# A change to a kernel

A Trainium2 kernel in raw Bass. Each change is traced through the code before it is run; then its result is given, and at the end why.

## The inputs

From the reference program:

~~~python
D_MODEL = 1024
BATCH = 1
SEQ = 256
DEPTH = 2
N_MIXERS = 2
N_HEADS = 16
HEAD_DIM = D_MODEL // N_HEADS
BLOCK_Q = 128
POOL_WINDOWS = (2, 4, 8, 16)
N_POOL_GROUPS = len(POOL_WINDOWS)
POOL_GROUP = D_MODEL // N_POOL_GROUPS
D_FF = 2816
PLE_DIM = 256
EPS = 1e-6
CHUNK = 64
Q_BLOCK = 128
ROPE_THETA = 10000.0
LN_EPS = 1e-5
RMS_EPS = 1e-6
DN_ALPHA = (2 * DEPTH) ** 0.25
DN_BETA = (8 * DEPTH) ** -0.25
N_MLA = (DEPTH + 1) // 2
N_DSA = DEPTH // 2
MLA_HEADS = 8
MLA_NOPE = 128
MLA_ROPE = 64
MLA_V = 128
MLA_Q_RANK = 384
MLA_KV_RANK = 256
MLA_IN = MLA_Q_RANK + MLA_KV_RANK + MLA_ROPE
DSA_HEADS = 8
DSA_HEAD_DIM = D_MODEL // DSA_HEADS
IDX_HEADS = 8
IDX_DIM = 64
DSA_TOPK_MAX = 256
DSA_HD = DSA_HEADS * DSA_HEAD_DIM
DSA_IN = 3 * DSA_HD + IDX_HEADS * IDX_DIM + IDX_DIM + IDX_HEADS
PEER_HEADS = 8
PEER_NKEYS = 128
PEER_EXPERTS = PEER_NKEYS * PEER_NKEYS
PEER_QDIM = 256
PEER_TOPK = 16
PEER_TOK_BLOCK = 128
_drawn_inputs = setup_inputs
def setup_inputs(seed=0):
    out = dict(first_inputs(seed))
    for name, value in second_inputs(seed + 1).items():
        if name != "x":
            out[name + "_2"] = value
    return out
def setup_inputs(seed=0):
    import zlib
    import numpy as np
    out = dict(_drawn_inputs(seed))
    spreads = {}
    factors = {'q_norm': 3.008,
     'k_norm': 3.19,
     'norm_ple': 3.528,
     'mla_q_norm_2': 8.0,
     'mla_kv_norm_2': 8.0}
    for name, (base, spread) in spreads.items():
        noise = np.random.default_rng([zlib.crc32(name.encode()), seed]).standard_normal(out[name].shape)
        drawn = base * np.exp(spread * noise) if base else spread * noise
        out[name] = __import__('jax').numpy.asarray(drawn.astype(out[name].dtype))
    for name, factor in factors.items():
        out[name] = (out[name] * factor).astype(out[name].dtype)
    return out
~~~

## The kernel

This version passes the check below. Parts that the changes do not touch are left out, as marked.

~~~python
import numpy as np
from contextlib import ExitStack, contextmanager
import concourse.bass as bass
from concourse import mybir
F32 = mybir.dt.float32
F32R = mybir.dt.float32r
U32 = mybir.dt.uint32
ALU = mybir.AluOpType
ACT = mybir.ActivationFunctionType
AX_X = mybir.AxisListType.X
P = 128
D = 1024
T = 256
TB = T // P
KD = D // P
DEPTH = 2
D_FF = 2816
FC = D_FF // P
# ... lines 19 to 23 left out
H2 = 8
IDX = 64
KEEP = min(256, T // 4)
NK = 128
K16 = 16
UNIT = 1024
RAW, SPLIT = 6, 4
# ... lines 31 to 33 left out
TAKEN = -3e38
# ... lines 35 to 37 left out
IDENT, IOTA, HALF, ONE, QG, KG, G_MLA = 0, 128, 256, 257, 258, 259, 260
G_NORM = 265
G_LN = G_NORM + 8 * KD
N_CONST = G_LN + 2 * DEPTH * 2 * KD
ARENA = NK * T
# ... lines 43 to 49 left out
M_C, M_QR, M_ROT, M_QRT, M_KRD, M_KRT, M_RA, M_RB, M_SM, M_PT, M_ROPE = (
    0, 2048, 3072, 10240, 11264, 11520, 12288, 13312, 16384, 19456, 27136)
S_I, S_IROT, S_IT, S_KID, S_KIT, S_RA, S_RB, S_SM, S_PT, S_QROT, S_KROT, S_IDX, S_ROPE, S_RELU, S_W, S_SEL = (
    12288, 13568, 10240, 11264, 11520, 14592, 16640, 18688, 21760, 24832, 18688, 26880, 27648, 30720,
    31488, 32256)
E_Q, E_SK, E_S = 0, 4096, 28672
X_P0, X_P1, X_CA, X_CB, X_I1, X_I2, X_G = 0, 256, 512, 768, 1024, 1280, 1536
STICK_COLS, ROPE_COLS = PAIR + 2 * P, 768
def unit_plan():
    ffn = 3 * FC
    plan = []
    for i in range(DEPTH):
        plan += [("ffn", ffn)]
        plan += [("qkv", 3 * KD), ("wo", KD)] if i == 0 else [("pool", KD), ("grp", 2)]
        plan += [("ffn", ffn), ("gate", KD), ("ple", 3)]
    plan += [("mla_in", KD), ("mla_qr", 2), ("mla_qn", 3), ("mla_kn", 2), ("mla_v", 2), ("mla_o", KD)]
    plan += [("peer_q", 16), ("down", NK), ("up", NK)]
    plan += [("dsa_in", 4 * KD), ("dsa_o", KD)]
    plan += [("peer_q", 16), ("down", NK), ("up", NK)]
    return plan
SPREAD = 8
PAIRS = 3
POOL_HOT, ACT_HOT = 2, 2
TOPK_STEPS = 14
# ... lines 74 to 79 stand in the diff
    def value(self, sem):
        v = self.at.get(sem.name, 0)
        return v if self.i is None else v + self.step.get(sem.name, 0) * self.i
    def after(self, sem, n=1):
        self.at[sem.name] = self.at.get(sem.name, 0) + n
        return self.value(sem)
    skip = after
    @contextmanager
    def loop(self, turns, steps):
        base = dict(self.at)
        self.step = {s.name: n for s, n in steps}
        with self.eng.Fori(0, turns) as i:
            self.i = i
            yield i
        for name in set(self.at) | set(self.step):
            grew = self.at.get(name, 0) - base.get(name, 0)
            assert grew == self.step.get(name, 0), (name, grew, self.step.get(name, 0))
            self.at[name] = base.get(name, 0) + grew * turns
        self.i, self.step = None, {}
def program(nc, stream, x_in_dram, consts, stickc, poolc, scalec, ropec, lnc, subkeys, out):
    with ExitStack() as ctx:
# ... lines 101 to 103 left out
        arena = ctx.enter_context(nc.sbuf_tensor("arena", [P, ARENA], F32))
# ... lines 105 to 114 left out
        def sb(name, shape, dt=F32):
            return ctx.enter_context(nc.sbuf_tensor(name, shape, dt))
        def sem(name):
            return ctx.enter_context(nc.semaphore(name))
# ... lines 119 to 123 left out
        stats = sb("stats", [P, 48])
        pad = sb("pad", [P, 2048])
        hot = sb("hot", [P, 4, T])
        rank = sb("rank", [P, 112])
        rank_u = sb("rank_u", [P, 80], U32)
        ps = ctx.enter_context(nc.psum_tensor("ps", [P, 8, 512], F32))
        landed = [sem(f"landed{s}") for s in range(RAW)]
        hi_done = sem("hi_done")
        lo_done = sem("lo_done")
        unit_used = sem("unit_used")
        x_in, consts_in, stick_in, pool_in, rope_in, ln_in, subkeys_in = (
            sem(n) for n in ("x_in", "consts_in", "stick_in", "pool_in", "rope_in", "ln_in", "subkeys_in"))
        act_step = sem("act_step")
        dve_step = sem("dve_step")
        pool_step = sem("pool_step")
        pool_past = sem("pool_past")
        x_ready = sem("x_ready")
# ... lines 141 to 147 left out
        act_ready = sem("act_ready")
        turned_kept = sem("turned_kept")
        acc_kept = sem("acc_kept")
        silu_done = sem("silu_done")
        h_ready = sem("h_ready")
        h_hi_ready = sem("h_hi_ready")
# ... lines 154 to 175 left out
        scores_done = sem("scores_done")
        work_kept = sem("work_kept")
        scores_taken = sem("scores_taken")
        best_ready = sem("best_ready")
        gates_exp = sem("gates_exp")
# ... lines 181 to 183 left out
        hot2_done = sem("hot2_done")
        hot3_done = sem("hot3_done")
        gates_done = sem("gates_done")
        gates_used = sem("gates_used")
# ... lines 188 to 193 stand in the diff
            return arena[:, at:at + n]
        def tok(at, n):
            return area(at, TB * n).rearrange("p (b n) -> p b n", b=TB)
        def blk(at, n, w=T):
            return area(at, n * w).rearrange("p (k t) -> p k t", k=n)
        def acc(s, n=D):
            return ps[:, 4 * s:4 * s + 4, :].rearrange("p (b h) c -> p b (h c)", b=TB)[:, :, 0:n]
        diag, sq = tok(A_XN, P), tok(A_SQ, D)
        xT = blk(A_XN, KD)
        q_tok, k_tok, v_tok = tok(A_Q, D), tok(A_K, D), tok(A_V, D)
        qT, kT = blk(A_QT, KD), blk(A_KT, KD)
        silu, prod = blk(A_FFN, 2), blk(A_FFN + 2 * T, 2)
        keep = arena[:, :].rearrange("p (c t) -> p c t", t=T)
        stay, logw = blk(A_STAY, HEADS, PAIR), blk(A_LOGW, HEADS, PAIR)
        sigma = tok(A_Q, D)
# ... lines 209 to 221 stand in the diff
            sp.wait_ge(x_ready, TB * (4 * DEPTH + 2 * DEPTH))
            sp.dma_start(out.rearrange("(b p) d -> p b d", b=TB), x[:, :, :]).then_inc(out_done, 16)
            sp.wait_ge(out_done, 16)
        @block.gpsimd
        def _(pool):
# ... lines 227 to 229 left out
            def power(src, dst, n):
                pool.wait_ge(var_ready, t.after(var_ready))
                pool.tensor_tensor(small[:, dst:dst + n], small[:, src:src + n],
                                   cst[:, HALF:HALF + 1].broadcast_to([P, n]), ALU.pow).then_inc(rstd_ready, 1)
            def norm():
                for b in range(TB):
# ... lines 236 to 241 stand in the diff
                for p in range(N_PAIRS):
                    pool.wait_ge(soft_done, t.after(soft_done))
                    pool.tensor_tensor(stay[:, 2 * p:2 * p + 2, :], soft[:, 2 * (p % 2):2 * (p % 2) + 2, :], m,
                                       ALU.mult).then_inc(stay_ready, 1)
                for p in range(N_PAIRS):
                    pool.wait_ge(w_exp, t.after(w_exp))
                    w = logw[:, 2 * p:2 * p + 2, :]
# ... lines 249 to 254 stand in the diff
                    pool.dma_start(area(A_STICKC, STICK_COLS), stickc).then_inc(stick_in, 16)
                else:
                    pool.dma_start(area(A_POOLC, 2048), poolc).then_inc(pool_in, 16)
                    pool.dma_start(area(A_SCALE, D), scalec).then_inc(pool_in, 16)
                if i == 0:
                    power(32, 64, 32)
                    power(32, 64, 32)
                    pool.wait_ge(stick_in, t.after(stick_in, 16))
# ... lines 263 to 268 stand in the diff
            for i in range(DEPTH):
                at = M_ROPE if i == 0 else S_ROPE
                pool.dma_start(area(at, ROPE_COLS), ropec).then_inc(rope_in, 16)
                pool.dma_start(pad[:, :], lnc[2 * i]).then_inc(ln_in, 16)
                if i == 0:
                    power(0, 16, 4)
# ... lines 275 to 280 stand in the diff
                    pool.tensor_copy(first, hot[:, 0, bass.ds(n * 4 * HOT, 4 * HOT)]).then_inc(pool_step, 1)
                    pool.wait_ge(pool_step, t.after(pool_step))
                    pool.sem_inc(pool_past, 1)
                def one_hots(s):
                    for j in range(POOL_HOT):
                        ins = pool.tensor_scalar(first_hot[:, s, j, :], iota, first[:, 4 * s + j:4 * s + j + 1],
                                                 None, ALU.is_equal)
# ... lines 288 to 305 left out
        def _(act):
            t = Tally(act, {unit_used.name: -SPLIT})
            units = [0]
            def step(ins):
                ins.then_inc(act_step, 1)
                act.wait_ge(act_step, t.after(act_step))
            def split(n=1):
                for _ in range(n):
                    u = units[0]
                    units[0] += 1
                    act.wait_ge(landed[u % RAW], t.after(landed[u % RAW], 16))
                    free = t.after(unit_used)
                    if u >= SPLIT:
                        act.wait_ge(unit_used, free)
                    act.activation(w_hi[:, u % SPLIT, :], raw[:, u % RAW, :], ACT.Copy).then_inc(hi_done, 1)
            def unit_steps(n):
                return [(landed[s], 16 * n // RAW) for s in range(RAW)] + [(unit_used, n)]
            def squares(pending=0, first=False):
                for b in range(TB):
# ... lines 325 to 328 left out
                    act.activation(sq[:, b, :], x[:, b, :], ACT.Square,
                                   accum_out=small[:, 8 + b:9 + b]).then_inc(stat_ready, 1)
# ... lines 331 to 352 left out
            def keep_turned(dst, banks, gain=1.0):
                for n, b in enumerate(banks):
                    act.wait_ge(turned, t.after(turned))
                    act.activation(dst[:, 512 * n:512 * n + 512], ps[:, b, :], ACT.Copy,
                                   scale=gain).then_inc(turned_kept, 1)
            def product_done():
                act.wait_ge(unit_used, t.value(unit_used))
# ... lines 360 to 364 left out
            def norm(g, pending=0, first=False):
                squares(pending, first)
                turned_high(G_NORM + KD * g)
            def ffn():
                def chunk(s, units_after=1):
                    act.wait_ge(unit_used, t.value(unit_used) + units_after)
                    act.activation(silu[:, s, :], ps[:, 4 + s, 0:T], ACT.Silu).then_inc(silu_done, 1)
                    split()
                    act.wait_ge(h_ready, t.after(h_ready))
                    act.activation(h_hi[:, s, :], prod[:, s, :], ACT.Copy).then_inc(h_hi_ready, 1)
                    split(2)
# ... lines 376 to 403 left out
            def attention(sm_at, pt_at):
                sm, pT = blk(sm_at, H2, PAIR), blk(pt_at, H2, PAIR)
                for n in range(H2 + 2):
                    if n < H2:
                        act.wait_ge(max_ready, t.after(max_ready))
                        for b, (lo, hi) in enumerate(((0, P), (P, PAIR))):
                            ins = act.activation(sm[:, n, lo:hi], sm[:, n, lo:hi], ACT.Exp,
                                                 bias=stats[:, 2 * n + b:2 * n + b + 1],
                                                 accum_out=stats[:, 16 + 2 * n + b:17 + 2 * n + b])
                        ins.then_inc(e_done, 1)
                    if 1 <= n <= H2:
                        act.wait_ge(p_turned, t.after(p_turned))
                        act.activation(pT[:, n - 1, :], ps[:, 4 + (n - 1) % 2, 0:PAIR], ACT.Copy).then_inc(p_kept, 1)
                    if n >= 2:
                        heads_high(n - 2, 6 + n % 2)
            def layer_norm():
                for b in range(TB):
                    act.wait_ge(mean_ready, t.after(mean_ready))
# ... lines 422 to 427 stand in the diff
                    split(SPLIT)
                    act.wait_ge(consts_in, 16)
                    turned_high(G_NORM)
                else:
                    norm(4 * i, 2)
# ... lines 433 to 457 left out
            for i in range(DEPTH):
# ... lines 459 to 462 left out
                if i == 0:
# ... lines 464 to 470 left out
                    for c, (lo, hi) in enumerate(((0, Q_RANK), (Q_RANK, Q_RANK + KV_RANK))):
                        for b in range(TB):
                            ins = act.activation(sq[:, b, lo:hi], c_tok[:, b, lo:hi], ACT.Square,
                                                 accum_out=small[:, 8 + 2 * c + b:9 + 2 * c + b])
# ... lines 475 to 502 left out
                else:
# ... lines 504 to 516 left out
                    act.activation(area(S_KIT, T), ps[:, 2, 0:T], ACT.Copy).then_inc(turned_kept, 1)
# ... lines 518 to 527 left out
                    keep_acc(v_tok, 1)
                    keep_turned(area(A_QT, 2048), range(4))
                    keep_turned(area(A_KT, 2048), range(4, 8))
                    attention(S_SM, S_PT)
# ... lines 532 to 537 stand in the diff
                    split()
                for r in range(8):
                    act.wait_ge(scores_done, t.after(scores_done))
                    act.activation(area(E_S + 512 * r, 512), ps[:, 4 + r % 4, :], ACT.Copy).then_inc(work_kept, 1)
                def activate(c, j):
                    act.wait_ge(unit_used, t.value(unit_used) + 1)
                    act.activation(keep[:, bass.ds(c, 1), :].rearrange("p a t -> p (a t)"),
                                   ps[:, 4 + j % 4, 0:T], ACT.Gelu).then_inc(work_kept, 1)
# ... lines 546 to 564 left out
                def distances(q, s):
                    for j in range(4 - ACT_HOT, 4):
                        ins = act.activation(near[:, 4 * s + j, :], iota, ACT.Abs,
                                             bias=hot[:, 1, bass.ds(q * 4 + j, 1)], scale=-1.0)
                    ins.then_inc(act_step, 1)
                def one_hots(q, s):
                    for j in range(4 - ACT_HOT, 4):
                        ins = act.activation(second_hot[:, s, j, :], near[:, 4 * s + j, :], ACT.Relu,
                                             bias=hot[:, 2, bass.ds(q * 4 + j, 1)],
                                             scale=hot[:, 3, bass.ds(q * 4 + j, 1)])
# ... lines 575 to 593 left out
                def chunk_high(c, j):
                    act.activation(act_hi[:, j, :], keep[:, bass.ds(c, 1), :].rearrange("p a t -> p (a t)"),
                                   ACT.Copy).then_inc(eh_hi, 1)
# ... lines 597 to 602 left out
                for j in range(NK % TURN - RING):
                    split()
                    chunk_high(NK - NK % TURN + RING + j, j % RING)
                split(RING)
                layer_norm()
        @block.vector
# ... lines 609 to 614 stand in the diff
            def split(n=1):
                for _ in range(n):
                    u = units[0]
                    units[0] += 1
                    dve.wait_ge(hi_done, t.after(hi_done))
                    dve.tensor_tensor(w_lo[:, u % RAW, :], raw[:, u % RAW, :],
                                      w_hi[:, u % SPLIT, :].bitcast(F32), ALU.subtract).then_inc(lo_done, 1)
            def product_done(pending=0):
                dve.wait_ge(unit_used, t.at[hi_done.name] + pending - SPLIT)
            def variance(b, at, eps):
                dve.wait_ge(stat_ready, t.after(stat_ready))
                dve.tensor_scalar(small[:, b:b + 1], small[:, at + b:at + b + 1], 1.0 / D, eps, ALU.mult,
                                  ALU.add).then_inc(var_ready, 1)
# ... lines 628 to 642 left out
            def turned_ln():
                for b in range(4):
                    dve.wait_ge(turned_hi, t.after(turned_hi))
                    dve.tensor_tensor(act_lo[:, 2 * b:2 * b + 2, :], xT[:, 2 * b:2 * b + 2, :],
                                      act_hi[:, 2 * b:2 * b + 2, :].bitcast(F32), ALU.subtract).then_inc(act_ready, 1)
            def norm(g, pending=0, late=0):
                for b in range(TB):
                    variance(b, 8, EPS)
                    if b == 0 and pending == 1:
                        split()
                    dve.wait_ge(rstd_ready, t.after(rstd_ready))
                    dve.tensor_scalar(diag[:, b, :], ident, small[:, 16 + b:17 + b], None,
                                      ALU.mult).then_inc(rows_ready, 1)
                    if b < pending and pending > 1:
                        split()
# ... lines 658 to 663 stand in the diff
                                      ALU.mult).then_inc(h_ready, 1)
                    split()
                    dve.wait_ge(h_hi_ready, t.after(h_hi_ready))
                    dve.tensor_tensor(h_lo[:, s, :], prod[:, s, :], h_hi[:, s, :].bitcast(F32),
# ... lines 668 to 676 stand in the diff
                    dve.scalar_tensor_tensor(x[:, b, :], acc(0)[:, b, :], 0.5, x[:, b, :], ALU.mult,
                                             ALU.add).then_inc(x_ready, 1)
            def head_norm(rows, scale, eps):
                dve.wait_ge(acc_kept, t.after(acc_kept))
                flat = rows.rearrange("p b n -> p (b n)")
# ... lines 682 to 685 left out
                dve.tensor_scalar(small[:, 32:64], small[:, 32:64], scale, eps, ALU.mult,
                                  ALU.add).then_inc(var_ready, 1)
# ... lines 688 to 733 left out
            def heads_of(at, h, d, row=None, off=0):
                row = row or h * d
                return tok(at, row)[:, :, off:off + h * d].rearrange("p b (h d) -> p b h d", h=h)
            def attention(sm_at, mask, scale):
                sm = blk(sm_at, H2, PAIR)
                parts = ((0, P), (P, PAIR))
                for n in range(H2 + 3):
# ... lines 741 to 750 left out
                    if 1 <= n <= H2:
                        m = n - 1
                        dve.wait_ge(e_done, t.after(e_done))
                        step(dve.reciprocal(stats[:, 32 + 2 * (m % 8):34 + 2 * (m % 8)], stats[:, 16 + 2 * m:18 + 2 * m]))
                        for b, (lo, hi) in enumerate(parts):
                            ins = dve.tensor_scalar(sm[:, m, lo:hi], sm[:, m, lo:hi],
                                                    stats[:, 32 + 2 * m + b:33 + 2 * m + b], None, ALU.mult)
# ... lines 758 to 765 stand in the diff
                    dve.tensor_scalar(small[:, 12 + b:13 + b], small[:, 8 + b:9 + b], -1.0 / D, None,
                                      ALU.mult).then_inc(mean_ready, 1)
# ... lines 768 to 774 stand in the diff
                                      ALU.add, ALU.mult).then_inc(rows_ready, 1)
            def finish_x():
                dve.wait_ge(ln_in, t.after(ln_in, 16))
                for b in range(TB):
                    xb = x[:, b, :]
                    step(dve.tensor_tensor(xb, xb, ln_g, ALU.mult))
                    dve.tensor_tensor(xb, xb, ln_b, ALU.add).then_inc(x_ready, 1)
# ... lines 782 to 816 left out
            for i in range(DEPTH):
# ... lines 818 to 857 left out
                else:
# ... lines 859 to 897 left out
                    rope(heads_of(S_KROT, H2, P), heads_of(A_K, H2, P), heads_of(S_RA, H2, P),
                         heads_of(S_RB, H2, P), wide, 64).then_inc(rows_ready, 1)
                    for n in range(KEEP // 8):
# ... lines 901 to 905 left out
                        step(dve.match_replace(work[:, P:PAIR], rank[:, 8:16], work[:, P:PAIR], TAKEN))
                    split(max(0, KD - KEEP // 8))
                    t.skip(acc_kept)
                    step(dve.tensor_scalar(sel, work, TAKEN / 2, NEG, ALU.is_gt, ALU.mult))
                    attention(S_SM, sel, P ** -0.5)
                split(KD - 1)
# ... lines 912 to 918 stand in the diff
                val, best, idx_f, ab_f = rank[:, 0:32], rank[:, 32:48], rank[:, 48:80], rank[:, 80:112]
                idx_u, pos, ab_u = rank_u[:, 0:32], rank_u[:, 32:48], rank_u[:, 48:80]
                grid = lambda a: a.rearrange("p (a b) -> p a b", a=K16)
                row16 = lambda a: a.unsqueeze(1).broadcast_to([P, K16, K16])
                col16 = lambda a: a.unsqueeze(2).broadcast_to([P, K16, K16])
                i16 = cst[:, IOTA:IOTA + K16]
                def take(n):
                    dve.tensor_copy(p0, arena[:, bass.ds(n * T + E_S, T)]).then_inc(scores_taken, 1)
                    dve.wait_ge(scores_taken, t.after(scores_taken))
                def first8(n):
                    for f in range(2):
                        ins = dve.max(val[:, 16 * f:16 * f + 8], p0[:, NK * f:NK * f + NK])
                    step(ins)
                def first8_at(n):
                    for f in range(2):
                        v, row = val[:, 16 * f:16 * f + 8], slice(NK * f, NK * f + NK)
                        dve.max_index(idx_u[:, 16 * f:16 * f + 8], v, p0[:, row])
                        ins = dve.match_replace(p1[:, row], v, p0[:, row], TAKEN)
                    step(ins)
                def second8(n):
# ... lines 939 to 941 left out
                def second8_at(n):
                    for f in range(2):
                        v, row = val[:, 16 * f + 8:16 * f + 16], slice(NK * f, NK * f + NK)
# ... lines 945 to 947 left out
                def best8(n):
# ... lines 949 to 952 left out
                def best16(n):
                    step(dve.max(best[:, 8:16], cb))
                    dve.tensor_copy(pad[:, bass.ds(n * K16 + X_G, K16)], best)
                    step(dve.max_index(pos[:, 8:16], best[:, 8:16], cb))
                    dve.tensor_scalar(ab_u[:, 0:16], pos, 4, None, ALU.logical_shift_right)
                    step(dve.tensor_scalar(ab_u[:, 16:32], pos, 15, None, ALU.bitwise_and))
                    step(dve.tensor_copy(ab_f, ab_u))
                def decode(n):
                    step(dve.tensor_tensor(eq, i16.unsqueeze(1).broadcast_to([P, 2 * K16, K16]),
                                           ab_f.unsqueeze(2).broadcast_to([P, 2 * K16, K16]), ALU.is_equal))
                    for f in range(2):
                        half = eq[:, K16 * f:K16 * f + K16, :]
                        ins = dve.tensor_tensor(half, half, row16(idx_f[:, K16 * f:K16 * f + K16]), ALU.mult)
                    step(ins)
# ... lines 967 to 972 stand in the diff
                def pair(n):
                    take(n)
                    for j in range(SPREAD):
                        split()
# ... lines 977 to 1039 left out
        def _(pe):
            t = Tally(pe)
            units = [0]
            def unit():
                pe.wait_ge(lo_done, t.after(lo_done))
                units[0] += 1
                return units[0] - 1
            def mm3(dst, lhs, rhs, first, last, **kw):
                pe.matmul(dst, lhs[0], rhs[0], start=first, stop=False, **kw)
                pe.matmul(dst, lhs[0], rhs[1], start=False, stop=False, **kw)
                return pe.matmul(dst, lhs[1], rhs[0], start=False, stop=last, **kw)
            def w(s, lo, n):
                return w_hi[:, s % SPLIT, lo:lo + n], w_lo[:, s % RAW, lo:lo + n]
            def a(k, lo=0, n=T):
                return act_hi[:, k, lo:lo + n], act_lo[:, k, lo:lo + n]
# ... lines 1055 to 1088 left out
            def norm():
                turn_x(True)
# ... lines 1091 to 1128 left out
                def scores(p):
                    if p >= 3:
                        pe.wait_ge(z_used, t.after(z_used))
                    for h in range(2):
                        z, r = ps[:, 2 + 2 * (p % 3) + h, :], slice(64 * h, 64 * h + 64)
                        pe.matmul(z[:, 0:T], kT[r, p, 0:P], qT[r, p, 0:T], start=True, stop=True)
                        ins = pe.matmul(z[:, T:PAIR], kT[r, p, P:T], qT[r, p, P:T], start=True, stop=True)
                    ins.then_inc(z_done, 1)
# ... lines 1137 to 1164 left out
                def scores(h):
                    if h >= 4:
                        pe.wait_ge(s_used, t.after(s_used))
                    s, both = ps[:, h % 4, :], terms(h)
                    for lo, q0, keys in ((0, 0, P), (P, P, T)):
                        for n, (k, q) in enumerate(both):
                            ins = pe.matmul(s[:, lo:lo + keys], q[:, q0:q0 + P], k[:, 0:keys], start=n == 0,
                                            stop=n == len(both) - 1)
                    ins.then_inc(s_done, 1)
# ... lines 1174 to 1251 left out
            for i in range(DEPTH):
# ... lines 1253 to 1332 left out
                rows(0, KD, fresh=False)
                turn_x()
                def expert_features(bank, fresh=False):
                    s = unit()
                    for k in range(KD):
                        if fresh and k % 2 == 0:
# ... lines 1339 to 1344 stand in the diff
                    expert_features(n % 4, n == 0)
                pe.wait_ge(work_kept, t.after(work_kept, 4))
                pe.wait_ge(subkeys_in, t.after(subkeys_in, 16))
                queries, keys = blk(E_Q, 16), blk(E_SK, 16, NK)
                for r in range(8):
# ... lines 1350 to 1355 left out
                    ins.then_inc(scores_done, 1)
# ... lines 1357 to 1398 left out
def _columns(w, chunk=P):
# ... lines 1400 to 1438 left out
        down = v["peer_w_down_2"][i].reshape(NK, NK, KD, P)
# ... lines 1440 to 1492 left out
    for at, dim in ((0, ROPE), (512, P)):
        inv = np.float32(10000.0) ** (-np.arange(0, dim, 2, dtype=np.float32) / np.float32(dim))
        ang = np.arange(T, dtype=np.float32)[:, None] * inv[None, :].astype(np.float32)
        half = dim // 2
# ... lines 1497 to 1499 left out
    chunk = np.arange(T) // 64
# ... lines 1501 to 1529 left out
~~~

## The check

Each version is built for the chip and then run in the instruction-level simulator with its race detector on. The run must end, and the outputs must be finite and agree with the reference within bounds. A version can fail by a data race, a semaphore race, a deadlock, NaN or inf, wrong values, a read of memory that it has not written, or a refusal by the build. The simulator fills memory that was never written with NaN and refuses most reads of bytes that still belong to an earlier tile.

## Change 1, to the kernel above

~~~diff
--- before.py
+++ after.py
@@ -74,6 +74,26 @@
 KEPT_MLA = 3 + 1 + DEPTH + 1
 N_UNITS = sum(n for _, n in unit_plan()) + SPLIT
 N_UNITS += N_UNITS % RAW
+def unit_at(name, n):
+    at = 0
+    for part, count in unit_plan():
+        if part == name:
+            if n == 0:
+                return at
+            n -= 1
+        at += count
+    raise ValueError(name)
+DOWN_1, UP_1 = unit_at("down", 1), unit_at("up", 1)
+N_MAIN = DOWN_1
+RELAY_IN, RELAY_OUT = 6, 6
+A_RELAY_IN, A_RELAY_OUT = 0, 6144
+RELAY_PLAN = [2] + [2, 1] * 9 + [1, 2] + [0]
+PER_FFN = sum(RELAY_PLAN)
+ITEMS = TB * H2
+PICKS = ITEMS * K16
+DOWN_RING, UP_RING, DIAG_RING = 6, 12, 8
+E_INDEX, E_DIAG, E_DOWN, E_UP, E_XP = 6144, 6400, 7424, 13568, 25856
+Q_EARLY = 5
 class Tally:
     def __init__(self, eng, start=()):
         self.eng, self.at, self.step, self.i = eng, dict(start), {}, None
@@ -188,6 +208,19 @@
         eh_hi = sem("eh_hi")
         eh_ready = sem("eh_ready")
         out_done = sem("out_done")
+        relay_in = [sem(f"relay_in{s}") for s in range(RELAY_IN)]
+        relay_out = [sem(f"relay_out{s}") for s in range(RELAY_OUT)]
+        relay_turned = sem("relay_turned")
+        query_kept = sem("query_kept")
+        score_kept = sem("score_kept")
+        index_ready = sem("index_ready")
+        down_row = [sem(f"down_row{s}") for s in range(DOWN_RING)]
+        up_row = [sem(f"up_row{s}") for s in range(UP_RING)]
+        dot_done = sem("dot_done")
+        gelu_done = sem("gelu_done")
+        weight_ready = sem("weight_ready")
+        diag_ready = sem("diag_ready")
+        up_used = sem("up_used")
         ident = cst[:, IDENT:IDENT + P]
         iota = cst[:, IOTA:IOTA + P]
         def area(at, n):
@@ -209,13 +242,20 @@
         ln_g, ln_b = pad[:, 0:D], pad[:, D:2 * D]
         N_PAIRS = HEADS // 2
         near = pad[:, 0:HOT * 4 * NK].rearrange("p (s n) -> p s n", n=NK)
+        down_rows = nc.dram_tensor("down_rows", [NK * NK, D], F32)
+        index = area(E_INDEX, PICKS).bitcast(U32)
+        dots, gelus, gates, weights = (hot[:, n, :] for n in range(4))
+        diags, down_in, up_in = blk(E_DIAG, DIAG_RING, NK), blk(E_DOWN, DOWN_RING, D), blk(E_UP, UP_RING, D)
+        def item_units(n):
+            u = Q_EARLY + n
+            return [] if n % 2 or u >= 2 * H2 else [v for v in (u, u + 1) if v < 2 * H2]
         block = ctx.enter_context(nc.Block())
         @block.sync
         def _(sp):
             sp.dma_start(x[:, :, :], x_in_dram.rearrange("(b p) d -> p b d", b=TB)).then_inc(x_in, 16)
             for u in range(RAW):
                 sp.dma_start(raw[:, u, :], stream[u]).then_inc(landed[u], 16)
-            with sp.Fori(1, N_UNITS // RAW) as i:
+            with sp.Fori(1, -(-N_MAIN // RAW)) as i:
                 for s in range(RAW):
                     sp.wait_ge(unit_used, i * RAW + (s - RAW + 1))
                     sp.dma_start(raw[:, s, :], stream[i * RAW + s]).then_inc(landed[s], 16)
@@ -236,6 +276,43 @@
                     power(b, 16 + b, 1)
             def x_changed():
                 pool.wait_ge(x_ready, t.after(x_ready, TB))
+            def relay(f):
+                first = f * PER_FFN
+                def load(n):
+                    s = (first + n) % RELAY_IN
+                    if n >= RELAY_IN:
+                        pool.wait_ge(relay_turned, first + n - RELAY_IN + 1)
+                    pool.dma_start(area(A_RELAY_IN + UNIT * s, UNIT),
+                                   stream[DOWN_1 + first + n]).then_inc(relay_in[s], 16)
+                for n in range(RELAY_IN):
+                    load(n)
+                for n in range(PER_FFN):
+                    s = (first + n) % RELAY_OUT
+                    pool.wait_ge(relay_turned, first + n + 1)
+                    for a in range(4):
+                        rows = down_rows[P * (first + n):P * (first + n) + P, T * a:T * a + T]
+                        pool.dma_start(rows.rearrange("(c r) k -> r c k", r=32),
+                                       arena[32 * a:32 * a + 32, A_RELAY_OUT + UNIT * s:A_RELAY_OUT + UNIT * s + UNIT]
+                                       .rearrange("r (c k) -> r c k", c=4)).then_inc(relay_out[s], 16)
+                    if n + RELAY_IN < PER_FFN:
+                        load(n + RELAY_IN)
+                for s in range(RELAY_OUT):
+                    pool.wait_ge(relay_out[s], 64 * len(range(s, first + PER_FFN, RELAY_OUT)))
+            def gather():
+                stream_rows = stream.rearrange("u p n -> (u p) n")
+                for n in range(ITEMS):
+                    pool.wait_ge(index_ready, n + 1)
+                    for k in range(K16):
+                        p = K16 * n + k
+                        at = bass.IndirectOffsetOnAxis(ap=index[:, p:p + 1], axis=0)
+                        if p >= DOWN_RING:
+                            pool.wait_ge(dot_done, p - DOWN_RING + 1)
+                        pool.indirect_dma_start(down_in[:, p % DOWN_RING, :], None, down_rows[:, :],
+                                                at).then_inc(down_row[p % DOWN_RING], 16)
+                        if p >= UP_RING:
+                            pool.wait_ge(up_used, p - UP_RING + 1)
+                        pool.indirect_dma_start(up_in[:, p % UP_RING, :], None, stream_rows, at,
+                                                element_offset=UP_1 * P * UNIT).then_inc(up_row[p % UP_RING], 16)
             def stick_breaking():
                 m = area(A_STICKC, PAIR).unsqueeze(1).broadcast_to([P, 2, PAIR])
                 soft = blk(A_SOFT, 4, PAIR)
@@ -249,6 +326,7 @@
                     pool.tensor_tensor(w, w, m, ALU.mult).then_inc(w_ready, 1)
             for i in range(DEPTH):
                 norm()
+                relay(2 * i)
                 x_changed()
                 norm()
                 if i == 0:
@@ -263,6 +341,7 @@
                     stick_breaking()
                 x_changed()
                 norm()
+                relay(2 * i + 1)
                 x_changed()
                 norm()
                 x_changed()
@@ -275,6 +354,12 @@
                 norm()
                 x_changed()
                 pool.dma_start(area(E_SK, 2048), subkeys[i]).then_inc(subkeys_in, 16)
+                if i == 1:
+                    gather()
+                    pool.dma_start(pad[:, :], lnc[2 * i + 1]).then_inc(ln_in, 16)
+                    norm()
+                    x_changed()
+                    continue
                 pool.wait_ge(hot_ready, t.after(hot_ready, 3))
                 first = small[:, 80:80 + 4 * HOT]
                 def indices(n):
@@ -422,6 +507,55 @@
                     act.activation(sq[:, b, :], x[:, b, :], ACT.Square,
                                    bias=small[:, 12 + b:13 + b],
                                    accum_out=small[:, 10 + b:11 + b]).then_inc(stat_ready, 1)
+            def gathered():
+                used = t.value(unit_used)
+                def keep_query(u):
+                    act.wait_ge(unit_used, used + u + 1)
+                    act.activation(area(E_Q + T * u, T), ps[:, 4 + u % 2, 0:T],
+                                   ACT.Copy).then_inc(query_kept, 1)
+                def keep_scores(h):
+                    act.wait_ge(scores_done, t.after(scores_done))
+                    act.activation(area(E_S + 512 * h, 512), ps[:, 6 + h % 2, :], ACT.Copy).then_inc(score_kept, 1)
+                def exp_gates(n):
+                    act.wait_ge(best_ready, t.after(best_ready))
+                    e = gates[:, K16 * n:K16 * n + K16]
+                    act.activation(e, e, ACT.Exp, bias=stats[:, n:n + 1],
+                                   accum_out=stats[:, 16 + n:17 + n]).then_inc(gates_exp, 1)
+                def gelu(g):
+                    act.wait_ge(dot_done, 4 * g + 4)
+                    act.activation(gelus[:, 4 * g:4 * g + 4], dots[:, 4 * g:4 * g + 4], ACT.Gelu).then_inc(gelu_done, 1)
+                def diagonals(g):
+                    act.wait_ge(weight_ready, g + 1)
+                    for p in range(4 * g, 4 * g + 4):
+                        if p >= DIAG_RING:
+                            act.wait_ge(up_used, p - DIAG_RING + 1)
+                        act.activation(diags[:, p % DIAG_RING, :], ident, ACT.Copy,
+                                       scale=weights[:, p:p + 1]).then_inc(diag_ready, 1)
+                for u in range(Q_EARLY):
+                    keep_query(u)
+                    if u == 0:
+                        split()
+                    if u % 2 == 0 and u:
+                        keep_scores(u // 2 - 1)
+                exp_gates(0)
+                for n in range(ITEMS):
+                    units = item_units(n)
+                    for g in range(4):
+                        gelu(4 * n + g)
+                        if 4 * n + g:
+                            diagonals(4 * n + g - 1)
+                        if g < len(units):
+                            split()
+                        if n == 0 and g == 1:
+                            exp_gates(1)
+                        if g == 2:
+                            for u in units:
+                                keep_query(u)
+                        if g == 3 and units:
+                            keep_scores(units[0] // 2)
+                    if n + 2 < ITEMS:
+                        exp_gates(n + 2)
+                diagonals(4 * ITEMS - 1)
             for i in range(DEPTH):
                 if i == 0:
                     squares(0, True)
@@ -532,6 +666,10 @@
                 split(KD)
                 layer_norm()
                 turned_ln(2 * i)
+                if i == 1:
+                    gathered()
+                    layer_norm()
+                    continue
                 for n in range(2 * H2):
                     act.wait_ge(unit_used, t.value(unit_used) + 1)
                     act.activation(area(E_Q + T * n, T), ps[:, 4 + n % 4, 0:T], ACT.Copy).then_inc(work_kept, 1)
@@ -609,6 +747,7 @@
         def _(dve):
             t = Tally(dve)
             units = [0]
+            relayed = [0]
             def step(ins):
                 ins.then_inc(dve_step, 1)
                 dve.wait_ge(dve_step, t.after(dve_step))
@@ -658,6 +797,18 @@
                 split(max(0, pending - TB) + late)
                 turned_low(G_NORM + KD * g)
             def ffn():
+                def relay(n):
+                    dve.wait_ge(relay_in[n % RELAY_IN], 16 * (n // RELAY_IN + 1))
+                    if n >= RELAY_OUT:
+                        dve.wait_ge(relay_out[n % RELAY_OUT], 64 * (n // RELAY_OUT))
+                    dve.transpose(area(A_RELAY_OUT + UNIT * (n % RELAY_OUT), UNIT)
+                                  .rearrange("p (c k s) -> p c k s", c=4, k=KD),
+                                  area(A_RELAY_IN + UNIT * (n % RELAY_IN), UNIT)
+                                  .rearrange("p (k c r) -> p c k r", k=KD, c=4)).then_inc(relay_turned, 1)
+                def relays(c):
+                    for _ in range(RELAY_PLAN[c]):
+                        relay(relayed[0])
+                        relayed[0] += 1
                 def chunk(s, units_after=2):
                     dve.wait_ge(silu_done, t.after(silu_done))
                     dve.tensor_tensor(prod[:, s, :], silu[:, s, :], ps[:, 4 + s, T:2 * T],
@@ -668,9 +819,10 @@
                                       ALU.subtract).then_inc(h_lo_ready, 1)
                     split(units_after)
                 chunk(0)
-                with t.loop(5, [(silu_done, 4), (h_hi_ready, 4), (hi_done, 12)]):
-                    for j in range(4):
-                        chunk((j + 1) % 2)
+                relays(0)
+                for c in range(1, FC - 1):
+                    chunk(c % 2)
+                    relays(c)
                 chunk(1, 1)
                 product_done(1)
                 for b in range(TB):
@@ -758,8 +910,11 @@
                         ins.then_inc(p_ready, 1)
                     if n >= 3:
                         heads_low(n - 3, 6 + (n - 3) % 2)
-            def layer_norm():
-                product_done(1)
+            def layer_norm(rows=False):
+                if rows:
+                    dve.wait_ge(up_used, PICKS)
+                else:
+                    product_done(1)
                 for b in range(TB):
                     step(dve.scalar_tensor_tensor(x[:, b, :], x[:, b, :], ALPHA, acc(0)[:, b, :], ALU.mult,
                                                   ALU.add, accum_out=small[:, 8 + b:9 + b]))
@@ -768,7 +923,7 @@
                 dve.wait_ge(mean_ready, t.after(mean_ready, TB))
                 for b in range(TB):
                     variance(b, 10, LN_EPS)
-                    if b == 0:
+                    if b == 0 and not rows:
                         split()
                     dve.wait_ge(rstd_ready, t.after(rstd_ready))
                     dve.tensor_scalar(x[:, b, :], x[:, b, :], small[:, 12 + b:13 + b], small[:, 16 + b:17 + b],
@@ -912,7 +1067,8 @@
                 layer_norm()
                 turned_ln()
                 finish_x()
-                split(2 * H2)
+                if i == 0:
+                    split(2 * H2)
                 p0, p1 = pad[:, X_P0:X_P0 + T], pad[:, X_P1:X_P1 + T]
                 ca, cb = pad[:, X_CA:X_CA + T], pad[:, X_CB:X_CB + T]
                 eq = pad[:, X_P0:X_P0 + 2 * T].rearrange("p (k a) -> p k a", a=K16)
@@ -967,6 +1123,86 @@
                     step(dve.tensor_reduce(pad[:, X_I1:X_I1 + 2 * T].rearrange("p (f t) -> p f t", f=2)
                                            [:, :, bass.ds(n * K16, K16)],
                                            eq.rearrange("p (f k) a -> p f k a", f=2), AX_X, ALU.add))
+                def rows_gathered():
+                    def scores_of(n):
+                        return area(E_S + T * n, T)
+                    def first8(n):
+                        if n % 2 == 0:
+                            dve.wait_ge(score_kept, n // 2 + 1)
+                        for f in range(2):
+                            ins = dve.max(val[:, 16 * f:16 * f + 8], scores_of(n)[:, NK * f:NK * f + NK])
+                        step(ins)
+                    def first8_at(n):
+                        for f in range(2):
+                            v, row = val[:, 16 * f:16 * f + 8], slice(NK * f, NK * f + NK)
+                            dve.max_index(idx_u[:, 16 * f:16 * f + 8], v, scores_of(n)[:, row])
+                            ins = dve.match_replace(p1[:, row], v, scores_of(n)[:, row], TAKEN)
+                        step(ins)
+                    def best16(n):
+                        step(dve.max(best[:, 8:16], cb))
+                        dve.tensor_copy(gates[:, K16 * n:K16 * n + K16], best)
+                        dve.tensor_scalar(stats[:, n:n + 1], best[:, 0:1], -1.0, None, ALU.mult).then_inc(best_ready, 1)
+                        step(dve.max_index(pos[:, 8:16], best[:, 8:16], cb))
+                        dve.tensor_scalar(ab_u[:, 0:16], pos, 4, None, ALU.logical_shift_right)
+                        step(dve.tensor_scalar(ab_u[:, 16:32], pos, 15, None, ALU.bitwise_and))
+                        step(dve.tensor_copy(ab_f, ab_u))
+                    def decode(n):
+                        step(dve.tensor_tensor(eq, i16.unsqueeze(1).broadcast_to([P, 2 * K16, K16]),
+                                               ab_f.unsqueeze(2).broadcast_to([P, 2 * K16, K16]), ALU.is_equal))
+                        for f in range(2):
+                            half = eq[:, K16 * f:K16 * f + K16, :]
+                            ins = dve.tensor_tensor(half, half, row16(idx_f[:, K16 * f:K16 * f + K16]), ALU.mult)
+                        step(ins)
+                        key = pad[:, X_I1:X_I1 + 2 * K16]
+                        step(dve.tensor_reduce(key.rearrange("p (f k) -> p f k", f=2),
+                                               eq.rearrange("p (f k) a -> p f k a", f=2), AX_X, ALU.add))
+                        dve.scalar_tensor_tensor(index[:, K16 * n:K16 * n + K16], key[:, K16:2 * K16], float(NK),
+                                                 key[:, 0:K16], ALU.mult, ALU.add).then_inc(index_ready, 1)
+                    chain = [first8, first8_at, second8, second8_at, best8, best16, decode]
+                    def finish_gates(n):
+                        dve.wait_ge(gates_exp, t.after(gates_exp))
+                        step(dve.reciprocal(stats[:, 32 + n:33 + n], stats[:, 16 + n:17 + n]))
+                        e = gates[:, K16 * n:K16 * n + K16]
+                        step(dve.tensor_scalar(e, e, stats[:, 32 + n:33 + n], None, ALU.mult))
+                    def weigh(g):
+                        dve.wait_ge(gelu_done, g + 1)
+                        c = slice(4 * g, 4 * g + 4)
+                        dve.tensor_tensor(weights[:, c], gelus[:, c], gates[:, c], ALU.mult).then_inc(weight_ready, 1)
+                    x_rows = tok(E_XP, D)
+                    dve.wait_ge(x_ready, TB * (4 * DEPTH + 3))
+                    for b in range(TB):
+                        ins = dve.tensor_copy(x_rows[:, b, :].rearrange("p (a k s) -> p a k s", a=4, k=KD),
+                                              x[:, b, :].rearrange("p (k a s) -> p a k s", k=KD, a=4))
+                    step(ins)
+                    def dot(p, b):
+                        dve.wait_ge(down_row[p % DOWN_RING], 16 * (p // DOWN_RING + 1))
+                        dve.scalar_tensor_tensor(
+                            down_in[:, p % DOWN_RING, :], down_in[:, p % DOWN_RING, :], 1.0, x_rows[:, b, :], ALU.mult, ALU.mult,
+                            accum_out=dots[:, p:p + 1]).then_inc(dot_done, 1)
+                    split()
+                    for piece in chain:
+                        piece(0)
+                    for n in range(ITEMS):
+                        units = item_units(n)
+                        for k in range(K16):
+                            dot(K16 * n + k, n % 2)
+                            if k == 0:
+                                finish_gates(n)
+                            if n == 0 and k < 14:
+                                chain[k % 7](1 + k // 7)
+                            elif 0 < n < ITEMS - 2 and k % 2 == 0 and k < 14:
+                                chain[k // 2](n + 2)
+                            if k % 4 == 3:
+                                g = 4 * n + k // 4
+                                if g:
+                                    weigh(g - 1)
+                                if k // 4 < len(units):
+                                    split()
+                    weigh(4 * ITEMS - 1)
+                if i == 1:
+                    rows_gathered()
+                    layer_norm(True)
+                    continue
                 dve.wait_ge(work_kept, t.after(work_kept, 2 * H2 + 8))
                 t.skip(work_kept, NK)
                 pieces = [first8, first8_at, second8, second8_at, best8, best16, decode]
@@ -1339,6 +1575,57 @@
                             pe.wait_ge(act_ready, t.after(act_ready))
                         ins = mm3(ps[:, 4 + bank, 0:T], w(s, P * k, P), a(k), k == 0, k == KD - 1)
                     ins.then_inc(unit_used, 1)
+                def rows_gathered():
+                    queries, keys = blk(E_Q, 16), blk(E_SK, 16, NK)
+                    pe.wait_ge(subkeys_in, t.after(subkeys_in, 16))
+                    def query(u):
+                        if u >= 2:
+                            pe.wait_ge(query_kept, u - 1)
+                        s = unit()
+                        for k in range(KD):
+                            if u == 0 and k % 2 == 0:
+                                pe.wait_ge(act_ready, t.after(act_ready))
+                            ins = mm3(ps[:, 4 + u % 2, 0:T], w(s, P * k, P), a(k), k == 0,
+                                      k == KD - 1)
+                        ins.then_inc(unit_used, 1)
+                    def scores(h):
+                        pe.wait_ge(query_kept, 2 * h + 2)
+                        if h >= 2:
+                            pe.wait_ge(score_kept, h - 1)
+                        for b in range(TB):
+                            for f in range(2):
+                                ins = pe.matmul(ps[:, 6 + h % 2, T * b + NK * f:T * b + NK * f + NK],
+                                                queries[:, 2 * h + f, P * b:P * b + P], keys[:, 2 * h + f, :],
+                                                start=True, stop=True)
+                        ins.then_inc(scores_done, 1)
+                    def use_rows(g):
+                        n = g // 4
+                        for p in range(4 * g, 4 * g + 4):
+                            pe.wait_ge(diag_ready, p + 1)
+                            pe.wait_ge(up_row[p % UP_RING], 16 * (p // UP_RING + 1))
+                            for half in range(2):
+                                ins = pe.matmul(ps[:, 2 * (n % 2) + half, :], diags[:, p % DIAG_RING, :],
+                                                up_in[:, p % UP_RING, 512 * half:512 * half + 512],
+                                                start=n < 2 and p % K16 == 0,
+                                                stop=n >= ITEMS - 2 and p % K16 == K16 - 1)
+                            ins.then_inc(up_used, 1)
+                    for u in range(Q_EARLY):
+                        query(u)
+                        if u % 2 == 0 and u:
+                            scores(u // 2 - 1)
+                    for n in range(ITEMS):
+                        units = item_units(n)
+                        for g in range(4):
+                            if 4 * n + g:
+                                use_rows(4 * n + g - 1)
+                            if g < len(units):
+                                query(units[g])
+                            if g == 3 and units:
+                                scores(units[0] // 2)
+                    use_rows(4 * ITEMS - 1)
+                if i == 1:
+                    rows_gathered()
+                    continue
                 for n in range(2 * H2):
                     if n >= 4:
                         pe.wait_ge(work_kept, t.after(work_kept))
~~~

### Trace

1. Hunks in order.
- Constants: `DOWN_1`, `UP_1`, `N_MAIN`, `RELAY_PLAN`, ring sizes, and arena offsets for relays (0, 6144) and gathers.
- New semaphores: `relay_in/out`, `relay_turned`, `query_kept`, `score_kept`, `index_ready`, `down_row/up_row`, `dot_done`, `gelu_done`, `weight_ready`, `diag_ready`, `up_used`.
- DRAM tensor `down_rows`; views on `hot` and the arena; sync's stream loop shortened.
- Pool: `relay(f)` in four FFNs, `gather()` for i == 1, then the `lnc` load into `pad`.
- ACT: `gathered()`. DVE: `relay` within an unrolled FFN, `layer_norm(rows)`, no `split(2 * H2)` for i == 1, `rows_gathered()`.
- PE: `rows_gathered()` with banks 0-3 for sums, 4-5 for queries, 6-7 for scores.

2. Unit counts. Depth 0 gives 66+24+8+66+8+3 = 175 and depth 1 gives 66+8+2+66+8+3 = 153, total 328. MLA's 25 makes 353. peer_q, down and up make 625, dsa makes 665, peer_q 681. So `DOWN_1` = 681 and `UP_1` = 809. Sync runs i = 1..113, loading up to unit 683, and its last wait is 683-5 = 678. That is below the 681 increments of `unit_used`, so sync ends.

3. Do ACT and DVE split exactly the units PE uses? At `gathered`, ACT is four ahead: 669 split, `used` = 665. `item_units` gives [5,6], [7,8], [9,10], [11,12], [13,14], [15] for n = 0, 2, ..., 10: eleven units, plus one early split, 12. 669+12 = 681. DVE does one `split()` and eleven in the items. The early split needs `unit_used` 666, which query 0 provides. Counts agree.

4. FFN plan. `[2] + [2,1]*9 + [1,2] + [0]` has 22 entries and sums to 32; four FFNs give 128 units = `NK`. Unrolled chunks c = 1..20 replace 5 turns of 4, parity (j+1)%2 = c%2, 60 splits in both, and 60 is a multiple of 4 and 6. The Tally advances by the same 20/20/60.

5. Relay rings. Unit 0 waits `relay_in[0]` 16; unit 6 waits 32 and `relay_out[0]` 64; unit 32 uses slot 2, `relay_in` 16*6 = 96 and `relay_out` 64*5 = 320. Pool's closing wait after f = 0 for slot 2 is 64*len(range(2,32,6)) = 320. Unit 127, slot 1, waits 16*22 and 64*21. Could increments of two uses mix? Four DMAs of 16 share one semaphore, but each wait asks for their full sum, and the next four start only after `relay_turned`, whose transpose waited for that sum. The full count means landed data, as the Trainium skill's DMA page says.

6. Layout. The transpose acts on 32x32 blocks (VectorE page), so out[32a+r, c, k, s] = in[32a+s, k, c, r]. The DMA stores expert 32c+r, columns 256a+32k+s, holding d = 128k+32a+s. `x_rows` takes `(k a s)` to `(a k s)`, the same order. Each operand has three free dimensions, SBUF to SBUF.

7. Relay arena overlap. Relays hold 0..12288 during an FFN. Pool begins loads after its `power` calls, so the previous stage's sums are already in `x`. Output buffers are drained before the next `power`. `sq`, `diag`, `xT`, `silu` and `prod` could coincide, and A_SQ, A_XN, A_FFN are left out. This cannot be settled here.

8. Gather arena: E_Q 0..4096, E_SK..6144, index 6144..6400, diags ..7424, down 7424..13568, up 13568..25856, E_XP 25856..27904, E_S 28672..32768. They are disjoint and inside 32768. `down_rows` is fully written, and Pool waited every `relay_out` before `gather()`.

9. Queries and scores. Query u reuses bank 4+u%2 after `query_kept` u-1, that is after u-2 was kept. Score h needs 2h+2 queries and reuses its bank after `score_kept` h-1. At n = 0, `scores(2)` needs 6 and ACT has kept 7 by then; at n = 10, `scores(7)` needs 16 and gets 16. Each PE write and ACT read of a bank is ordered.

10. Is there a cycle among the engines? Item 0: DVE finishes chain(0) from `score_kept` 1, which ACT gives before `exp_gates(0)`. Dots 0-3 release gelu(0), then ACT splits before DVE's split at k = 3 waits. At k = 7, `weigh(0)` needs gelu(0); ACT's `diagonals(0)` follows gelu(1), needing dot 7, already done. PE's `use_rows(0)` follows, then query 6. Pool's up gather 12 waits `up_used` 1, obtainable with downs up to 7 only. In general row p-12 is weighed by dot p-5 at the latest, whose down row was issued earlier. Diagonals 8-11 need `up_used` 1..4, group 0.

11. Middle and last items. At n = 2, item 4's `first8` needs `score_kept` 3, supplied in ACT's n = 0, g = 3. Item n+2's best is made at k = 10 of item n, and `exp_gates(n+2)` follows that item. For n = 13 this is item 15; items 14 and 15 make no more. `finish_gates(1)` needs `gates_exp` 3, supplied at n = 0, g = 1. Final calls are `weigh(63)`, `diagonals(63)`, `use_rows(63)`, ending at `up_used` 256. No cycle appears.

12. Row rings. Down slot p%6 is refilled after `dot_done` p-5, and the dot waited for `down_row` in full. Up slot p%12 follows `up_used` p-11. Each slot has its own semaphore with one DMA in flight.

13. PSUM accumulation. Item n is head n//2, block n%2, banks 2*(n%2)+half, matching `acc(0)`. `start` is set only at p%16 == 0 for n = 0 and 1, once per bank. Queries and scores are in other banks, so their starts clear no sum bits, by the PSUM page's per-bank zero region.

14. DVE same-engine reads. `decode`, `finish_gates` and `best16` put `step` before each dependent read. Column ranges in `stats` reach 47 of 48. `hot` has 256 columns for 256 picks. The reload of `pad` comes after `index_ready` 16, the increment of the last instruction reading `pad`.

15. Tail. DVE's wait for `x_ready` 2*11 = 22 is met by its own `finish_x`: 16 + 4 + 2. `layer_norm(True)` lacks a `finish_x` behind it before `continue`; ACT's old path also ends in `layer_norm()`, so the last `finish_x` presumably stands after the loop, in left-out lines.

16. Legality and values. `accum_out` with MULT, MULT is assumed to sum, as the ADD form in `layer_norm` does; the skill does not say. The expert index key1*128+key0 depends on the left-out stream layout. Both remain open without a sign of error.

17. Forecast. No printed line shows a fault. The riskiest new access is the relay in arena 0..12288 beside the norm's buffers; its drain is closed by `pool.wait_ge(relay_out[s], 64 * len(...))`, while the offsets of `sq` and `xT` remain unseen. For the gathers, `pool.wait_ge(up_used, p - UP_RING + 1)` closes slot reuse. The version should pass.

Verdict before the run: it passes the check (chance of passing: 73 in 100).

### Result

The version passed the check. It also gave the right result on a Trainium2 chip.

## Why change 1 passed

A near version failed with a data race:

~~~text
RaceCondition: Single-core race (core 0)
READ(x) without proper synchronization with prior op WRITE(x) which is DVE instruction #2269, but this READ is only synchronized with DVE instructions through #2268.
Prior Instruction I-9700 : DVE TensorTensor wait:S[dve_step]>=292 out=[dt.float32@x_set+1024:[[2048, 128], [1, 1024]]] in=[dt.float32@x_set+1024:[[2048, 128], [1, 1024]], dt.float32@pad_set+1024:[[2048, 128], [1, 1024]]] op=AluOpType.add  update:S[x_ready]++1
Current Instruction I-9702 : DVE TensorCopy out=[dt.float32@arena_set+26880:[[32768, 128], [1, 1024]]] in=[dt.float32@x_set+1024:[[2048, 128], [32, 4], [128, 8], [1, 32]]]  update:S[dve_step]++1
~~~

From that version to this one (the hunks that bear on the fault; 4 others are left out):

~~~diff
--- before.py
+++ after.py
@@ -1169,5 +1169,6 @@
                         c = slice(4 * g, 4 * g + 4)
                         dve.tensor_tensor(weights[:, c], gelus[:, c], gates[:, c], ALU.mult).then_inc(weight_ready, 1)
-                    junk, x_rows = area(E_JUNK, D), tok(E_XP, D)
+                    x_rows = tok(E_XP, D)
+                    dve.wait_ge(x_ready, TB * (4 * DEPTH + 3))
                     for b in range(TB):
                         ins = dve.tensor_copy(x_rows[:, b, :].rearrange("p (a k s) -> p a k s", a=4, k=KD),
~~~

The weakest place is the start of `rows_gathered()` on DVE. `finish_x()` ends with `dve.tensor_tensor(xb, xb, ln_b, ALU.add).then_inc(x_ready, 1)`, and `x_rows` is then copied from `x`. The add for b = 0 is covered, because the `step` on the next multiply waits for a later DVE instruction. The add for b = 1 increments only `x_ready`, so without the new line DVE itself does not wait for it before the copy. The new line `dve.wait_ge(x_ready, TB * (4 * DEPTH + 3))` waits for 2 * 11 = 22, which is 16 from the main stages, 4 from depth 0 and 2 from this `finish_x()`.

The near version lacks that wait. Its message pairs exactly these instructions: I-9700, the add into `x_set+1024`, and I-9702, the copy from `x_set+1024` to `arena_set+26880` (25856 + 1024). DVE was synchronized only through #2268, one instruction short of the add, #2269.

The deciding rule is that issue order on DVE does not order a write before a later read. The message applies it, and the Trainium skill's VectorE page measures stale same-engine reads. The same page reports that one intervening DVE op removed the stale read. The block-0 copy likely stands between the pair here, so harm from the near version on a chip is uncertain (not run).

The trace in hindsight. The forecast was right. Step 15 came closest: it counts the wait as "16 + 4 + 2" = 22, which recounts correctly, but uses it only to show that the wait can be met. It never says that the wait orders the last `ln_b` add before the `x_rows` copy, and step 14's list of same-engine reads omits that copy. Step 17 names the relay's arena range as the riskiest access instead. Steps 7 and 15 rest on left-out lines (the norm buffers' offsets, the last `finish_x`), and step 16 on an assumption about `accum_out` and on the unseen stream layout. The passing result settles those doubts for this version, in the simulator and in the chip's correct output.

To carry over. When a change adds a DVE read right after a helper whose last write increments only a semaphore meant for other engines, check that DVE itself waits for that last increment, block by block. Reaching the count is one question; which write the wait covers is another.
